# A change to a kernel

A Trainium2 kernel in Tile for eight cores. Each change is traced through the code before it is run; then its result is given, and at the end why.

## The inputs

From the reference program:

~~~python
D_MODEL = 1024
BATCH = 1
SEQ = 256
DEPTH = 2
GRID_W = 64
CTX_LEN = 256
N_HEADS = 8
N_KV_HEADS = 2
HEAD_DIM = 64
GROUP = N_HEADS // N_KV_HEADS
WINDOW = 128
BLOCK = 128
ROPE_BASE = 10000.0
ROPE_FREQS = HEAD_DIM // 4
CONF_W = 256
CONF_K = 31
SC_W = 256
SC_K = 3
FN_W = 256
FN_GROUPS = 4
FN_GROUP_W = FN_W // FN_GROUPS
N_BRANCH = 4
Q_W = N_HEADS * HEAD_DIM
KV_W = N_KV_HEADS * HEAD_DIM
IN_SIZES = (Q_W, KV_W, KV_W, 2 * CONF_W, SC_W, SC_W, SC_W, FN_W, N_BRANCH * D_MODEL)
IN_W = Q_W + 2 * KV_W + 2 * CONF_W + 3 * SC_W + FN_W + N_BRANCH * D_MODEL
D_FF = 2816
FFN_K = 3
EPS = 1e-6
NEG_INF = -1e30
kernel_name = "hybrid_parallel_mixer_dit_block"
_drawn_inputs = setup_float32
def setup_float32(seed: int = 0) -> dict:
    key = jax.random.key(0)
    ks = jax.random.split(key, 25)
    D = D_MODEL
    def nrm(k, shape, s):
        return jax.random.normal(k, shape, jnp.float32) * s
    return {
        "x": nrm(ks[0], (BATCH, SEQ, D), 1.0),
        "c": nrm(ks[1], (BATCH, D), 1.0),
        "ctx": nrm(ks[2], (BATCH, CTX_LEN, D), 1.0),
        "c_ctx": nrm(ks[3], (D,), 1.0),
        "w_ada": nrm(ks[4], (DEPTH, D, 6 * D), 0.5 * D ** -0.5),
        "b_ada": nrm(ks[5], (DEPTH, 6 * D), 0.02),
        "g_mix": 1.0 + nrm(ks[6], (DEPTH, D), 0.02),
        "w_in": nrm(ks[7], (DEPTH, D, IN_W), D ** -0.5),
        "attn_sink": nrm(ks[8], (DEPTH, N_HEADS), 1.0),
        "conf_dw_w": nrm(ks[9], (DEPTH, CONF_K, CONF_W), CONF_K ** -0.5),
        "conf_dw_b": nrm(ks[10], (DEPTH, CONF_W), 0.02),
        "conf_ln_g": 1.0 + nrm(ks[11], (DEPTH, CONF_W), 0.02),
        "conf_ln_b": nrm(ks[12], (DEPTH, CONF_W), 0.02),
        "sc_w": nrm(ks[13], (DEPTH, SC_K, SC_W), SC_K ** -0.5),
        "w_br_attn": nrm(ks[14], (DEPTH, Q_W, D), Q_W ** -0.5),
        "w_br_conf": nrm(ks[15], (DEPTH, CONF_W, D), CONF_W ** -0.5),
        "w_br_sconv": nrm(ks[16], (DEPTH, SC_W, D), SC_W ** -0.5),
        "w_br_fourier": nrm(ks[17], (DEPTH, FN_W, D), FN_W ** -0.5),
        "w_out": nrm(ks[18], (DEPTH, D, D), D ** -0.5),
        "g_ffn": 1.0 + nrm(ks[19], (DEPTH, D), 0.02),
        "w_up": nrm(ks[20], (DEPTH, D, 2 * D_FF), D ** -0.5),
        "ffn_dw_w": nrm(ks[21], (DEPTH, FFN_K, D_FF), FFN_K ** -0.5),
        "ffn_dw_b": nrm(ks[22], (DEPTH, D_FF), 0.02),
        "w_down": nrm(ks[23], (DEPTH, D_FF, D), D_FF ** -0.5),
        "g_final": 1.0 + nrm(ks[24], (D,), 0.02),
    }
def setup_float32(seed=0):
    import zlib
    import numpy as np
    out = dict(_drawn_inputs(seed))
    spreads = {}
    factors = {'ctx': 3.307,
     'g_mix': 4.827,
     'attn_sink': 8.0,
     'conf_dw_b': 64.0,
     'conf_ln_g': 200.0,
     'conf_ln_b': 200.0,
     'g_ffn': 20.199,
     'ffn_dw_b': 29.533,
     'g_final': 23.077}
    for name, (base, spread) in spreads.items():
        noise = np.random.default_rng([zlib.crc32(name.encode()), seed]).standard_normal(out[name].shape)
        drawn = base * np.exp(spread * noise) if base else spread * noise
        out[name] = __import__('jax').numpy.asarray(drawn.astype(out[name].dtype))
    for name, factor in factors.items():
        out[name] = (out[name] * factor).astype(out[name].dtype)
    return out
def setup_inputs():
    return {k: jnp.asarray(v).astype(jnp.bfloat16) for k, v in setup_float32(0).items()}
~~~

## The kernel

This version passes the check below. Parts that the changes do not touch are left out, as marked.

~~~python
import numpy as np
import ml_dtypes
from concourse import mybir
import concourse.bass as bass
bf = mybir.dt.bfloat16
f32 = mybir.dt.float32
i32 = mybir.dt.int32
AF = mybir.ActivationFunctionType
ALU = mybir.AluOpType
AX = mybir.AxisListType
E8 = ("core_a", "core_b", "hbm")
G = [list(range(8))]
EPS = 1e-6
C, X = 0, 1
# ... lines 15 to 32 left out
def const_tables():
    p = np.arange(128)
    ident = np.eye(128)
# ... lines 36 to 52 left out
    ct = (np.cos(tok) / 16.0).reshape(2, 128, 256).transpose(1, 0, 2).reshape(128, 512)
    st = (np.sin(tok) / 16.0).reshape(2, 128, 256).transpose(1, 0, 2).reshape(128, 512)
    shared = np.concatenate(
        [ident, perm, mask0, mask1, rep, np.cos(ang), np.sin(ang), ct, st], axis=1
# ... lines 57 to 65 left out
def kernel(tc, ins, outs):
    nc = tc.nc
    V, S, PE, GP, SP = nc.vector, nc.scalar, nc.tensor, nc.gpsimd, nc.sync
# ... lines 69 to 72 left out
    from contextlib import ExitStack
    with ExitStack() as es:
        W = es.enter_context(tc.sbuf_pool(name="weights", bufs=1))
        A = es.enter_context(tc.sbuf_pool(name="acts", bufs=1))
        T2 = es.enter_context(tc.sbuf_pool(name="temps", bufs=2))
        PS = es.enter_context(tc.psum_pool(name="psmm", bufs=4))
        PQ = es.enter_context(tc.psum_pool(name="pssm", bufs=4))
# ... lines 80 to 83 left out
        def wt(shape, dt=bf, base="w", tag=None):
            n = nm(base)
            return W.tile(shape, dt, name=n, tag=tag if tag is not None else n)
        BUFS = {"h": 4, "yrc": 2, "yrs": 2, "yrf": 2, "yra": 2, "gate": 4, "ex8": 5, "pd": 1,
                "sr": 3, "us": 2, "ysc": 2, "yfn": 2, "ya": 2, "vt": 3, "qT": 2, "kT": 3, "m": 2, "gd": 2,
                "xsnd": 2, "msnd": 2, "ssnd": 2, "yconf": 2, "rb": 2, "s2": 2, "rs": 3}
        def at(shape, dt=bf, base="a"):
            n = nm(base)
# ... lines 92 to 98 stand in the diff
            return PS.tile([128, 512], f32, name=nm("ps"), tag="mm")
        def psq():
            return PQ.tile([128, 512], f32, name=nm("pq"), tag="sm")
        def load(out, in_):
            return SP.dma_start(out=out, in_=in_)
        def loada(out, in_):
            return S.dma_start(out=out, in_=in_)
        ccol = wt([128, 2])
        load(ccol[:, 0:1], ins["c"].rearrange("o p -> p o"))
        loada(ccol[:, 1:2], ins["c_ctx"].rearrange("(p o) -> p o", o=1))
        xt = [at([128, 2, 1024], bf, "h") for _ in range(2)]
        xo = [at([128, 2, 128], bf, "xo") for _ in range(2)]
        src = [ins["ctx"][0], ins["x"][0]]
# ... lines 112 to 121 stand in the diff
        cosr = cst[:, 544:800]
        sinr = cst[:, 800:1056]
        ct = cst[:, 1056:1568].rearrange("p (k t) -> p k t", k=2)
        st = cst[:, 1568:2080].rearrange("p (k t) -> p k t", k=2)
# ... lines 126 to 130 left out
        Win, Wgt, Wbr, Wo, Wup, Wdn = ([None, None] for _ in range(6))
        def load_in(l):
            w = ins["w_in"][l].rearrange("(k p) c -> p k c", p=128)
            Win[l] = wt([128, 8, 416], tag="Win")
# ... lines 135 to 140 left out
            ):
                load(Win[l][:, :, o : o + n], w[:, :, bass.ds(off, n)])
                if l == 0 and o == 352:
                    load_small()
        def load_gt(l):
            w = ins["w_in"][l].rearrange("(k p) c -> p k c", p=128)
            Wgt[l] = wt([128, 8, 4, 128], tag="big0" if l else None)
            for i in (2, 3, 0, 1):
                load(Wgt[l][:, :, i, :], w[:, :, bass.ds(pid * 128 + 2304 + 1024 * i, 128)])
# ... lines 150 to 186 left out
        for s in (C, X):
            load(xo[s][:], src[s].rearrange("(t p) d -> p t d", p=128)[:, :, bass.ds(pid * 128, 128)])
# ... lines 189 to 193 left out
        for i, nme in enumerate(("conf_ln_g", "conf_ln_b")):
# ... lines 195 to 209 left out
        V.tensor_copy(identf[:], ident)
        def rsqrt_cols(ss, n, scale, base="rs"):
            v = tt_([128, n], f32, "msv")
            V.tensor_scalar(v[:], ss, scale, EPS, ALU.mult, ALU.add)
            h = tt_([128, n], i32, "rsh")
            V.tensor_scalar(h[:], v[:].bitcast(i32), 1, None, ALU.arith_shift_right)
            vh = tt_([128, n], f32, "rsv")
            V.tensor_scalar(vh[:], v[:], -0.5, None, ALU.mult)
            y = at([128, n], f32, "rs")
            V.tensor_scalar(y[:].bitcast(i32), h[:], -1, 0x5F3759DF, ALU.mult, ALU.add)
            a = tt_([128, n], f32, "rsa")
            for _ in range(2):
                for t in range(n):
# ... lines 223 to 232 stand in the diff
        def exchange(stream, sends):
            with tc.collective(
                replica_groups=G, shared_outs=[d for d, _, _ in sends], sems=len(sends), stream=stream
            ) as cc:
                incs = []
                for (d, sr, kw), sem in zip(sends, cc.sems):
                    incs.append(cc.remote_dma_broadcast_einops(d, sr, remote_sem=sem, **kw))
                for (d, sr, kw), sem, inc in zip(sends, cc.sems, incs):
                    cc.wait_inc(sem, inc, acquire=[d])
# ... lines 242 to 247 stand in the diff
        V.tensor_scalar(hc_[:], ccol[:], 0.5, None, ALU.mult)
        silc = wt([128, 2])
        V.scalar_tensor_tensor(silc[:], th[:], 1.0, hc_[:], ALU.add, ALU.mult)
        m0 = psq()
        for j in range(16):
            PE.matmul(m0[:, 2 * j : 2 * j + 2], lhsT=ada0[:, 128 * j : 128 * j + 128], rhs=silc[:], start=True, stop=True)
# ... lines 254 to 256 left out
        exchange("m", [(m0r[:], m0s[:], AG)])
        colb = psq()
        PE.matmul(colb[:, 0:96], lhsT=rows_b[:, :], rhs=ident[0:96, 0:96], start=True, stop=True)
        bada = wt([128, 96], f32)
        V.tensor_copy(bada[:], colb[:, 0:96])
        colg = psq()
        PE.matmul(colg[:, 0:16], lhsT=rows_g[:], rhs=ident[0:16, 0:16], start=True, stop=True)
        gmixc = wt([128, 16], f32)
        V.tensor_copy(gmixc[:], colg[:, 0:16])
        gmix = lambda l: gmixc[:, 8 * l : 8 * l + 8]
# ... lines 267 to 273 stand in the diff
            j1 = at([128, 1024], bf, "ex8")
            V.scalar_tensor_tensor(j1[:], xt[s][:, 1, :], 1.0, xt[s][:, 1, :], ALU.mult, ALU.mult, accum_out=ssq[:, 1:2])
            _, y_ = rsqrt_cols(ssq[:], 2, 1.0 / 1024)
            dg0 = tt_([128, 2, 128], bf, "dg0")
# ... lines 278 to 284 stand in the diff
                        PE.matmul(
                            p[:, 256 * kk + 128 * t : 256 * kk + 128 * t + 128],
                            lhsT=xt[s][:, t, 128 * (2 * k2 + kk) : 128 * (2 * k2 + kk) + 128],
# ... lines 288 to 290 left out
        V.tensor_reduce(m0f[:], m0r[:].rearrange("p r j -> p j r"), AX.X, ALU.add)
        m0v = m0f[:].rearrange("p (i s) -> p s i", s=2)
        Amix = [[None, None], [None, None]]
        Bmix = [[None, None], [None, None]]
        Affn = [[None, None], [None, None]]
# ... lines 296 to 302 stand in the diff
            a_ = wt([128, 8], f32)
# ... lines 304 to 310 stand in the diff
                if k % 2 == 0:
                    V.tensor_scalar(hT[0][s][:, k, :], p, a_, b_, ALU.mult, ALU.add)
                else:
                    S.activation(hT[0][s][:, k, :], p, AF.Identity, scale=a_, bias=b_)
        def load_xm(s):
            p = psq()
            for t in range(2):
                PE.matmul(p[:, 128 * t : 128 * t + 128], lhsT=xo[s][:, t, :], rhs=ident, start=True, stop=True)
            S.copy(xm[s][:], p[:, 0:256])
        cvp = psq()
        PE.matmul(cvp[:, 0:16], lhsT=rows_c[:].rearrange("i j c -> i (j c)"), rhs=ident[0:16, 0:16], start=True, stop=True)
        cvc = wt([128, 16], f32)
        V.tensor_scalar(cvc[:], cvp[:, 0:16], 0.5, None, ALU.mult)
        cdg = [wt([128, 8, 32]) for _ in range(2)]
        def mk_cdg(l):
            V.tensor_tensor(
                cdg[l][:], rep.unsqueeze(1).broadcast_to([128, 8, 32]),
                cvc[:, 8 * l : 8 * l + 8].unsqueeze(2).broadcast_to([128, 8, 32]), ALU.mult,
            )
        mk_cdg(0)
        cdp = psq()
        PE.matmul(cdp[0:32, 0:8], lhsT=rows_d[:], rhs=ident[0:8, 0:8], start=True, stop=True)
        cdc = wt([32, 8], f32)
        V.tensor_copy(cdc[:], cdp[0:32, 0:8])
        sdg = wt([32, 6, 32])
        V.tensor_tensor(
            sdg[:], ident[0:32, 0:32].unsqueeze(1).broadcast_to([32, 6, 32]),
            cdc[:, 2:8].unsqueeze(2).broadcast_to([32, 6, 32]), ALU.mult,
# ... lines 339 to 344 left out
        w2 = per[0:64, 8:72]
# ... lines 346 to 363 left out
        def mk_fdg(l):
            for j in range(3):
                n = 128 if j < 2 else 96
                for k in range(3):
                    V.tensor_scalar(fdg[l][0:n, j, k, 0:n], ident[0:n, 0:n], ffc[0:n, j, 3 * l + k : 3 * l + k + 1], None, ALU.mult)
        fbias = lambda l, j, n: ffc[0:n, j, 6 + l : 7 + l]
        full = wt([128, 2, 96], f32)
        def rest_mods(l):
# ... lines 372 to 392 left out
            for s in (C, X):
# ... lines 394 to 402 left out
                V.scalar_tensor_tensor(a_[:], f(4), 1.0, gffn(l), ALU.add, ALU.mult)
                Affn[l][s] = a_
                for v, dst, sc in ((2, gt1, 0.5), (5, gt2, 1.0)):
# ... lines 406 to 408 left out
                    dst[l][s] = g_
        def shift_rows(groups, bb, n):
            t = wt([2, n])
            o = 0
            for fn, wd in groups:
                p = psq()
                for k in range(8):
                    PE.matmul(p[0:2, 0:wd], lhsT=bb[:, k, :], rhs=fn(k), start=(k == 0), stop=(k == 7))
                S.copy(t[:, o : o + wd], p[0:2, 0:wd])
                o += wd
            return t
        def shift_ffn(l):
            return shift_rows([(lambda k: Wup[l][:, k, 0, :], 352), (lambda k: Wup[l][:, k, 1, :], 352)], Bb_ffn[l], 704)
        def shift_in(l):
            return shift_rows(
                [(lambda k: Win[l][:, k, :], 416), (lambda k: Wgt[l][:, k, :, :].rearrange("p g c -> p (g c)"), 512)],
                Bb_mix[l], 928,
            )
        glu = [at([128, 264], bf, "glu") for _ in range(2)]
        cxb = [at([32, 258], bf, "cxb") for _ in range(2)]
        abf = [at([128, 3, 2, 258], bf, "abf") for _ in range(2)]
        stdz = [at([128, 2, 2], bf, "stdz") for _ in range(2)]
        for s in (C, X):
            V.memset(glu[s][:], 0.0)
            V.memset(cxb[s][:], 0.0)
            V.memset(abf[s][:], 0.0)
            V.memset(stdz[s][:], 0.0)
        class Late:
            pass
# ... lines 438 to 444 stand in the diff
            lt = Late()
            ssum = tt_([128, 2], f32, "ssum")
# ... lines 447 to 479 stand in the diff
            else:
# ... lines 481 to 500 stand in the diff
                hi = min(256, 263 - o)
# ... lines 502 to 521 stand in the diff
                r2 = tt_([128, 256], bf, "r2")
                V.tensor_tensor(r1[:], qk[:], cosr, ALU.mult)
# ... lines 524 to 541 stand in the diff
                    cross = s == X and i == 1 - qb
                    PE.matmul(
                        sc_[qb][:, 128 * i : 128 * i + 128], lhsT=qT[:, 128 * qb : 128 * qb + 128],
                        rhs=kt_[:, 128 * b : 128 * b + 128], start=True, stop=not cross,
# ... lines 546 to 635 stand in the diff
            xc = tt_([128, 2, 256], f32, "cxc")
            for h in range(2):
# ... lines 638 to 652 stand in the diff
                S.activation(th[:], xc[:, h, :], AF.Tanh, scale=g_, bias=b_)
# ... lines 654 to 713 stand in the diff
                th = tt_([128, 256], f32, "th32")
                S.activation(th[0:n], pc[0:n, 0:256], AF.Tanh, bias=fbias(l, j, n))
# ... lines 716 to 721 stand in the diff
                for ss in range(2):
                    for j in range(3):
                        n = 128 if j < 2 else 96
                        S_ = 2 * s2 + ss
                        PE.matmul(
                            p[:, 256 * ss : 256 * ss + 256], lhsT=Wdn[l][0:n, j, 128 * S_ : 128 * S_ + 128],
                            rhs=gd[0:n, j, :], start=(j == 0), stop=(j == 2),
                        )
                dst = pd[:, 2 * s2 : 2 * s2 + 2, :].rearrange("p a f -> p (a f)")
                if s2 % 2 == 0:
                    V.tensor_copy(dst, p[:])
                else:
# ... lines 734 to 743 stand in the diff
                "sc": at([128, 2, 256], bf, "yrs"),
                "fn": at([128, 2, 256], bf, "yrf"),
# ... lines 746 to 809 stand in the diff
~~~

## The check

Each version is built for the chip and then run in the instruction-level simulator with its race detector on. The run must end, and the outputs must be finite and agree with the reference within bounds. A version can fail by a data race, a semaphore race, a deadlock, NaN or inf, wrong values, a read of memory that it has not written, or a refusal by the build. The simulator fills memory that was never written with NaN and refuses most reads of bytes that still belong to an earlier tile. Tile gives a tile its slot at its first write; tiles of one tag take their slots in the order in which the code first writes them, while other ready work may be reordered; a deadlock over slots is found when the kernel is built.

## Change 1, to the kernel above

~~~diff
--- before.py
+++ after.py
@@ -92,7 +92,7 @@
             if base in BUFS:
                 return A.tile(shape, dt, name=n, tag=base, bufs=BUFS[base])
             return A.tile(shape, dt, name=n, tag=n)
-        ONE = ("mg1", "mg2", "mg12", "cxc", "csq", "dg", "gl", "scx", "scb", "xsq")
+        ONE = ("mg1", "mg2", "mg12", "cxc", "csq", "dg", "gl", "xsq")
         def tt_(shape, dt, tag):
             return T2.tile(shape, dt, name=nm(tag), tag=tag, bufs=1 if tag in ONE else 2)
         def psum():
@@ -112,10 +112,10 @@
         cst = wt([128, 2080])
         ident = cst[:, 0:128]
         ada0 = wt([128, 2048], tag="big2")
-        loada(xt[C][:], src[C].rearrange("(t p) d -> p t d", p=128))
+        loada(xt[X][:], src[X].rearrange("(t p) d -> p t d", p=128))
         load(cst[:, 0:128], sh_dram[:, 0:128])
         load(ada0[:], ins["w_ada"][0][:, 0:2048])
-        loada(xt[X][:], src[X].rearrange("(t p) d -> p t d", p=128))
+        loada(xt[C][:], src[C].rearrange("(t p) d -> p t d", p=128))
         perm = cst[:, 128:256]
         masks = [cst[:, 256:384], cst[:, 384:512]]
         rep = cst[:, 512:544]
@@ -223,10 +223,12 @@
                     V.scalar_tensor_tensor(a[:, t : t + 1], y[:, t : t + 1], vh[:, t : t + 1], y[:, t : t + 1], ALU.mult, ALU.mult)
                 V.scalar_tensor_tensor(y[:], a[:], 1.5, y[:], ALU.add, ALU.mult)
             return v, y
-        def bcast_rows(y):
+        def bcast_diag(y):
             dg = tt_([128, 2, 128], f32, "dg")
             for t in range(2):
                 V.tensor_scalar(dg[:, t, :], identf[:], y[:, t : t + 1], None, ALU.mult)
+            return dg
+        def bcast_mm(dg):
             pb = psq()
             PE.matmul(pb[:, 0:256], lhsT=onesf[:], rhs=dg[:].rearrange("p t q -> p (t q)"), start=True, stop=True)
             return pb[:, 0:256]
@@ -242,6 +244,8 @@
         AG = dict(repeat="R p f -> S p R f")
         def AGP(h):
             return dict(repeat="R (p h) f -> S (R p) h f", sizes={"h": h})
+        ET = mybir.EngineType
+        es.enter_context(tc.manual_schedule(engines={ET.PE, ET.DVE, ET.Activation, ET.Pool}))
         th = tt_([128, 2], f32, "sil")
         S.activation(th[:], ccol[:], AF.Tanh, scale=0.5)
         hc_ = tt_([128, 2], f32, "silh")
@@ -267,7 +271,7 @@
         xm = [at([128, 256], f32, "xm") for _ in range(2)]
         hT = [[at([128, 8, 256], bf, "h") for _ in range(2)], [None, None]]
         pts_ = [[], []]
-        for s in (C, X):
+        for s in (X, C):
             ssq = tt_([128, 2], f32, "ssq")
             j0 = at([128, 1024], bf, "ex8")
             S.activation(j0[:], xt[s][:, 0, :], AF.Square, accum_out=ssq[:, 0:1])
@@ -278,7 +282,7 @@
             for t in range(2):
                 V.tensor_scalar(dg0[:, t, :], ident, y_[:, t : t + 1], None, ALU.mult)
             for k2 in range(4):
-                p = psum() if s == C else psq()
+                p = psum() if s == X else psq()
                 pts_[s].append(p)
                 for kk in range(2):
                     for t in range(2):
@@ -296,7 +300,7 @@
         gt1 = [[None, None], [None, None]]
         gt2 = [[None, None], [None, None]]
         Bb_mix, Bb_ffn = [None, None], [None, None]
-        for s in (C, X):
+        for s in (X, C):
             si = 1 - s
             b_ = wt([128, 8], f32)
             V.tensor_tensor(b_[:], m0v[:, si, 0:8], bada[:, 0:8], ALU.add)
@@ -304,7 +308,7 @@
             V.scalar_tensor_tensor(a_[:], m0v[:, si, 8:16], 1.0, bada[:, 8:16], ALU.add, ALU.add)
             V.tensor_tensor(a_[:], a_[:], gmix(0), ALU.mult)
             Amix[0][s], Bmix[0][s] = a_, b_
-        for s in (C, X):
+        for s in (X, C):
             for k in range(8):
                 p = pts_[s][k // 2][:, 256 * (k % 2) : 256 * (k % 2) + 256]
                 a_, b_ = Amix[0][s][:, k : k + 1], Bmix[0][s][:, k : k + 1]
@@ -438,7 +442,7 @@
         def arrive(s, sr, xr, A_):
             h = at([128, 8, 256], bf, "h")
             for k in range(8):
-                if k in (2, 5):
+                if k in (2, 4, 7):
                     S.activation(h[:, k, :], xr[:, k, :], AF.Identity, scale=A_[:, k : k + 1])
                 else:
                     V.tensor_scalar(h[:, k, :], xr[:, k, :], A_[:, k : k + 1], None, ALU.mult)
@@ -447,33 +451,34 @@
             V.tensor_reduce(ssum[:], sr[:].rearrange("p r t -> p t r"), AX.X, ALU.add)
             v, y = rsqrt_cols(ssum[:], 2, 1.0 / 1024)
             lt.y = y
+            lt.dg = bcast_diag(y)
             V.tensor_tensor(stdz[s][:, :, 1 - s], v[:], y[:], ALU.mult)
-            pb = bcast_rows(y)
-            rb = at([128, 256], f32, "rb")
-            S.copy(rb[:], pb)
-            lt.rb = rb
+            return h, lt
+        def scales(s, lt):
+            pb = bcast_mm(lt.dg)
             pr = psq()
             for t in range(2):
                 PE.matmul(pr[0:2, 128 * t : 128 * t + 128], lhsT=stdz[s][:, t, :], rhs=ident, start=True, stop=True)
             s2 = at([2, 256], bf, "s2")
             S.copy(s2[:], pr[0:2, 0:256])
+            rb = at([128, 256], f32, "rb")
+            V.tensor_copy(rb[:], pb)
+            lt.rb = rb
             lt.s2 = s2
-            return h, lt
         def proj(p, lhs, h, lt=None, wb=None):
             for k in range(8):
                 PE.matmul(p, lhsT=lhs(k), rhs=h[:, k, :], start=(k == 0), stop=(k == 7 and lt is None))
-            if lt is not None:
+            if lt is not None and wb is not None:
                 PE.matmul(p, lhsT=wb, rhs=lt.s2[:], start=False, stop=True)
-        def proj_tok(p, rhs, h, t, lt=None, wb=None):
-            for k in range(8):
-                PE.matmul(p, lhsT=h[:, k, 128 * t : 128 * t + 128], rhs=rhs(k), start=(k == 0), stop=(k == 7 and lt is None))
-            if lt is not None:
-                PE.matmul(p, lhsT=lt.s2[:, 128 * t : 128 * t + 128], rhs=wb, start=False, stop=True)
         kc_store = [None, None]
         vc_store = [None, None]
-        def values(l, p, lt, h, wb):
+        def values(l, p, h, lt, wb):
             for t in range(2):
-                proj_tok(p[:, 64 * t : 64 * t + 64], lambda k: Win[l][:, k, 352:416], h, t, lt, wb[:, 352:416] if lt else None)
+                o = p[:, 64 * t : 64 * t + 64]
+                for k in range(8):
+                    PE.matmul(o, lhsT=h[:, k, 128 * t : 128 * t + 128], rhs=Win[l][:, k, 352:416], start=(k == 0), stop=(k == 7 and lt is None))
+                if lt is not None:
+                    PE.matmul(o, lhsT=lt.s2[:, 128 * t : 128 * t + 128], rhs=wb[:, 352:416], start=False, stop=True)
             vt = at([128, 2, 64], bf, "vt")
             if lt is None:
                 S.copy(vt[:].rearrange("p t c -> p (t c)"), p[:, 0:128])
@@ -481,20 +486,59 @@
                 for t in range(2):
                     S.activation(vt[:, t, :], p[:, 64 * t : 64 * t + 64], AF.Identity, scale=lt.y[:, t : t + 1])
             return vt
+        def gates(l, h, lt, wb, out):
+            for a, b in ((2, 3), (0, 1)):
+                p = psum()
+                for i, g in enumerate((a, b)):
+                    proj(p[:, 256 * i : 256 * i + 256], lambda k: Wgt[l][:, k, g, :], h, lt, wb[:, 416 + 128 * g : 544 + 128 * g] if lt else None)
+                    if i == 0:
+                        yield
+                gt_ = at([128, 512], bf, "gate")
+                if lt is None:
+                    S.activation(gt_[:], p[:], AF.Tanh, scale=0.5)
+                else:
+                    gl = tt_([128, 512], f32, "gl")
+                    V.tensor_tensor(
+                        gl[:].rearrange("p (a t) -> p a t", a=2), p[:].rearrange("p (a t) -> p a t", a=2),
+                        lt.rb[:].unsqueeze(1).broadcast_to([128, 2, 256]), ALU.mult,
+                    )
+                    S.activation(gt_[:], gl[:], AF.Tanh, scale=0.5)
+                out.append(gt_)
+                yield
         def local(l, s, yr, h, lt=None, wb=None):
-            def pj(p, o, n):
-                proj(p, lambda k: Win[l][:, k, o : o + n], h, lt, wb[:, o : o + n] if lt else None)
-            def late(p, n, dt=f32):
+            def late(p, n):
                 if lt is None:
                     return p
-                t = tt_([128, 256], dt, "lt1")
+                t = tt_([128, 256], f32, "lt1")
                 V.tensor_tensor(t[0:n], p, lt.rb[0:n], ALU.mult)
                 return t[0:n]
-            p = psum()
+            def pj(d_, o, n):
+                proj(d_, lambda k: Win[l][:, k, o : o + n], h, lt)
+            def fin(d_, o, n):
+                if lt is not None:
+                    PE.matmul(d_, lhsT=wb[:, o : o + n], rhs=lt.s2[:], start=False, stop=True)
+            p, pk, p2 = psum(), psum(), psum()
             pj(p[:, 0:256], 0, 128)
+            pj(pk[:, 0:256], 224, 128)
+            if lt is not None:
+                pj(p2[0:96, 0:256], 128, 96)
+                scales(s, lt)
+            fin(p[:, 0:256], 0, 128)
+            fin(pk[:, 0:256], 224, 128)
             p1 = late(p[:, 0:256], 128)
             th = tt_([128, 256], f32, "th32")
             S.activation(th[32:64], p1[0:32], AF.Tanh, scale=0.5)
+            qT = at([64, 256], bf, "qT")
+            kT = at([64, 256], bf, "kT")
+            if s == X:
+                qk = tt_([128, 256], bf, "qk")
+                if lt is None:
+                    S.copy(qk[:], pk[:, 0:256])
+                else:
+                    V.tensor_tensor(qk[:], pk[:, 0:256], lt.rb[:], ALU.mult)
+            else:
+                V.tensor_copy(qT[:], pk[0:64, 0:256])
+                S.copy(kT[:], pk[64:128, 0:256])
             for j in range(4):
                 o = 15 - 8 * j
                 lo = max(0, -o)
@@ -502,20 +546,22 @@
                 V.scalar_tensor_tensor(
                     glu[s][32 * j : 32 * j + 32, o + lo : o + hi], th[32:64, lo:hi], 1.0, p1[32:64, lo:hi], ALU.add, ALU.mult
                 )
-            pj(p[:, 256:512], 224, 128)
-            pc = psq()
-            for i in range(8):
-                PE.matmul(pc[0:32, 0:256], lhsT=cdg[l][:, i, :], rhs=glu[s][:, i : i + 256], start=(i == 0), stop=(i == 7))
-            us = at([32, 256], bf, "us")
-            V.tensor_scalar(us[:], pc[0:32, 0:256], cdc[:, l : l + 1], None, ALU.add)
-            qT = at([64, 256], bf, "qT")
-            kT = at([64, 256], bf, "kT")
+            if lt is None:
+                pj(p2[0:96, 0:256], 128, 96)
+            fin(p2[0:96, 0:256], 128, 96)
+            p2l = late(p2[0:96, 0:256], 96)
+            fT = tt_([64, 256], bf, "fT")
+            S.copy(fT[:], p2l[0:64])
+            xs = tt_([128, 256], f32, "scx")
+            bs = xs[0:32]
+            S.copy(xs[96:128], p2l[64:96])
+            S.copy(bs, p1[64:96])
+            V.tensor_tensor(cxb[s][:, 1:257], p1[96:128], xs[96:128], ALU.mult)
+            vt = values(l, psq(), h, lt, wb)
+            if s == C:
+                kc_store[l], vc_store[l] = kT, vt
+            yield
             if s == X:
-                qk = tt_([128, 256], bf, "qk")
-                if lt is None:
-                    S.copy(qk[:], p[:, 256:512])
-                else:
-                    V.tensor_tensor(qk[:], p[:, 256:512], lt.rb[:], ALU.mult)
                 pr = psq()
                 PE.matmul(pr[:, 0:256], lhsT=perm, rhs=qk[:], start=True, stop=True)
                 r1 = tt_([128, 256], bf, "r1")
@@ -524,18 +570,19 @@
                 V.tensor_tensor(r2[:], pr[:, 0:256], sinr, ALU.mult)
                 V.tensor_tensor(qT[:], r1[0:64, :], r2[0:64, :], ALU.add)
                 V.tensor_tensor(kT[:], r1[64:128, :], r2[64:128, :], ALU.add)
-            else:
-                V.tensor_copy(qT[:], p[0:64, 256:512])
-                S.copy(kT[:], p[64:128, 256:512])
-            p2 = psum()
-            vt = values(l, p2, lt, h, wb)
-            if s == C:
-                kc_store[l], vc_store[l] = kT, vt
+            pc = psq()
+            for i in range(8):
+                PE.matmul(pc[0:32, 0:256], lhsT=cdg[l][:, i, :], rhs=glu[s][:, i : i + 256], start=(i == 0), stop=(i == 7))
+            us = at([32, 256], bf, "us")
+            S.activation(us[:], pc[0:32, 0:256], AF.Identity, bias=cdc[:, l : l + 1])
+            exchange(f"c{s}", [(yr["conf"][:], us[:], AGP(2))])
+            yield
             ya = at([64, 256], bf, "ya")
             keys = [(kc_store[l], vc_store[l], 0), (kc_store[l], vc_store[l], 1)]
             if s == X:
                 keys = [(kT, vt, 0), (kT, vt, 1)] + keys
             nk = len(keys)
+            pes, dens, esks = [], [], []
             sc_ = [psq() for _ in range(2)]
             for qb in range(2):
                 for i, (kt_, _, b) in enumerate(keys):
@@ -546,90 +593,74 @@
                     )
                     if cross:
                         PE.matmul(sc_[qb][:, 128 * i : 128 * i + 128], lhsT=ident, rhs=masks[qb], start=False, stop=True)
-            pj(p2[0:96, 256:512], 128, 96)
-            p2l = late(p2[0:96, 256:512], 96)
-            fT = tt_([64, 256], bf, "fT")
-            S.copy(fT[:], p2l[0:64])
-            xs = tt_([128, 256], f32, "scx")
-            bs = tt_([32, 256], f32, "scb")
-            S.copy(xs[96:128], p2l[64:96])
-            S.copy(bs[:], p1[64:96])
-            V.tensor_tensor(cxb[s][:, 1:257], p1[96:128], xs[96:128], ALU.mult)
-            dgrs, pes = [], []
             for qb in range(2):
                 ps_ = sc_[qb]
                 mx = tt_([128, 1], f32, "mx")
                 V.reduce_max(mx[:], ps_[:, 0 : 128 * nk], axis=AX.X)
                 nmx = tt_([128, 1], f32, "nmx")
                 V.tensor_scalar(nmx[:], mx[:], -0.125, nsink[:, l : l + 1], ALU.mult, ALU.min)
-                pe_ = tt_([128, 512], bf, "pexp")
-                den = tt_([128, 1], f32, "den")
+                pe_ = tt_([128, 128 * nk], bf, f"pexp{s}")
+                den = tt_([128, 1], f32, f"den{s}")
                 S.activation(pe_[:, 0 : 128 * nk], ps_[:, 0 : 128 * nk], AF.Exp, scale=0.125, bias=nmx[:], accum_out=den[:])
-                esk = tt_([128, 1], f32, "esk")
+                esk = tt_([128, 1], f32, f"esk{s}")
                 S.activation(esk[:], sinkf[:, l : l + 1], AF.Exp, bias=nmx[:])
-                V.tensor_tensor(den[:], den[:], esk[:], ALU.add)
-                dgr = tt_([128, 128], bf, "dgr")
-                V.reciprocal(den[:], den[:])
-                V.tensor_scalar(dgr[:], ident, den[:], None, ALU.mult)
-                dgrs.append(dgr)
                 pes.append(pe_)
-            py = psq()
-            for qb in range(2):
-                pT = psq()
-                for i in range(nk):
-                    PE.matmul(pT[:, 128 * i : 128 * i + 128], lhsT=pes[qb][:, 128 * i : 128 * i + 128], rhs=dgrs[qb][:], start=True, stop=True)
-                pts = tt_([128, 512], bf, "pts")
-                if qb == 0:
-                    V.tensor_copy(pts[:, 0 : 128 * nk], pT[:, 0 : 128 * nk])
-                else:
-                    S.copy(pts[:, 0 : 128 * nk], pT[:, 0 : 128 * nk])
-                for i, (_, vt_, b) in enumerate(keys):
-                    PE.matmul(py[0:64, 128 * qb : 128 * qb + 128], lhsT=vt_[:, b, :], rhs=pts[:, 128 * i : 128 * i + 128], start=(i == 0), stop=(i == nk - 1))
-            V.tensor_copy(ya[:], py[0:64, 0:256])
+                dens.append(den)
+                esks.append(esk)
+            yield
             pf = psq()
             for t in range(2):
                 PE.matmul(pf[:, 64 * t : 64 * t + 64], lhsT=fT[:, 128 * t : 128 * t + 128], rhs=w2, start=True, stop=True)
             fw = tt_([128, 2, 64], bf, "fw")
+            pc2 = psq()
+            for i in range(3):
+                PE.matmul(pc2[0:32, 0:256], lhsT=sdg[:, 3 * l + i, :], rhs=cxb[s][:, i : i + 256], start=(i == 0), stop=(i == 2))
+            ysc = at([32, 256], bf, "ysc")
             V.tensor_copy(fw[:].rearrange("p t c -> p (t c)"), pf[:, 0:128])
+            dgrs = []
+            for qb in range(2):
+                den = dens[qb]
+                V.tensor_tensor(den[:], den[:], esks[qb][:], ALU.add)
+                V.reciprocal(den[:], den[:])
+                dgr = tt_([128, 128], bf, f"dgr{s}")
+                V.tensor_scalar(dgr[:], ident, den[:], None, ALU.mult)
+                dgrs.append(dgr)
+            V.tensor_tensor(ysc[:], pc2[0:32, 0:256], bs, ALU.mult)
+            yield
             n_ = 0
             for half, tab in ((0, ct), (1, st)):
                 for t in range(2):
                     PE.matmul(pf[0:32, 256:512], lhsT=fw[:, t, 32 * half : 32 * half + 32], rhs=tab[:, t, :], start=(n_ == 0), stop=(n_ == 3))
                     n_ += 1
             yfn = at([32, 256], bf, "yfn")
+            ptss = []
+            for qb in range(2):
+                pT = psq()
+                for i in range(nk):
+                    PE.matmul(pT[:, 128 * i : 128 * i + 128], lhsT=pes[qb][:, 128 * i : 128 * i + 128], rhs=dgrs[qb][:], start=True, stop=True)
+                pts = tt_([128, 128 * nk], bf, f"pts{s}")
+                if qb == 0:
+                    V.tensor_copy(pts[:, 0 : 128 * nk], pT[:, 0 : 128 * nk])
+                else:
+                    S.copy(pts[:, 0 : 128 * nk], pT[:, 0 : 128 * nk])
+                ptss.append(pts)
             S.copy(yfn[:], pf[0:32, 256:512])
-            pc2 = psq()
-            for i in range(3):
-                PE.matmul(pc2[0:32, 0:256], lhsT=sdg[:, 3 * l + i, :], rhs=cxb[s][:, i : i + 256], start=(i == 0), stop=(i == 2))
-            ysc = at([32, 256], bf, "ysc")
-            V.tensor_tensor(ysc[:], pc2[0:32, 0:256], bs[:], ALU.mult)
-            gts = []
-            for a, b in ((2, 3), (0, 1)):
-                p = psum()
-                for i, g in enumerate((a, b)):
-                    proj(p[:, 256 * i : 256 * i + 256], lambda k: Wgt[l][:, k, g, :], h, lt, wb[:, 416 + 128 * g : 544 + 128 * g] if lt else None)
-                gt_ = at([128, 512], bf, "gate")
-                if lt is None:
-                    S.activation(gt_[:], p[:], AF.Tanh, scale=0.5)
-                else:
-                    gl = tt_([128, 512], f32, "gl")
-                    V.tensor_tensor(
-                        gl[:].rearrange("p (a t) -> p a t", a=2), p[:].rearrange("p (a t) -> p a t", a=2),
-                        lt.rb[:].unsqueeze(1).broadcast_to([128, 2, 256]), ALU.mult,
-                    )
-                    S.activation(gt_[:], gl[:], AF.Tanh, scale=0.5)
-                gts.append(gt_)
+            yield
+            py = psq()
+            for qb in range(2):
+                for i, (_, vt_, b) in enumerate(keys):
+                    PE.matmul(py[0:64, 128 * qb : 128 * qb + 128], lhsT=vt_[:, b, :], rhs=ptss[qb][:, 128 * i : 128 * i + 128], start=(i == 0), stop=(i == nk - 1))
+            V.tensor_copy(ya[:], py[0:64, 0:256])
             exchange(
                 s,
                 [
-                    (yr["conf"][:], us[:], AGP(2)),
                     (yr["sc"][:], ysc[:], AGP(2)),
                     (yr["fn"][:], yfn[:], AGP(2)),
                     (yr["attn"][:], ya[:], AGP(4)),
                 ],
             )
-            return gts
-        def conf_norm(l, u):
+            yield
+        def conf_norm(l, u, out):
             pm = psq()
             for h in range(2):
                 PE.matmul(pm[:, 0:256], lhsT=ones256, rhs=u[:, h, :], start=(h == 0), stop=(h == 1))
@@ -638,15 +669,19 @@
                 V.tensor_tensor(xc[:, h, :], u[:, h, :], pm[:, 0:256], ALU.subtract)
             sq = tt_([128, 2, 256], bf, "csq")
             S.activation(sq[:].rearrange("p h f -> p (h f)"), xc[:].rearrange("p h f -> p (h f)"), AF.Square)
+            yield
             pv = psq()
             for t in range(2):
                 for h in range(2):
                     PE.matmul(pv[:, t : t + 1], lhsT=sq[:, h, 128 * t : 128 * t + 128], rhs=ones[:, 0:1], start=(h == 0), stop=(h == 1))
             _, y_ = rsqrt_cols(pv[:, 0:2], 2, 1.0 / 256)
-            pb = bcast_rows(y_)
+            dg = bcast_diag(y_)
+            yield
+            pb = bcast_mm(dg)
             yc = at([128, 2, 256], bf, "yconf")
             for h in range(2):
                 V.tensor_tensor(xc[:, h, :], xc[:, h, :], pb, ALU.mult)
+            for h in range(2):
                 g_ = lnh[:, 2 * l + h : 2 * l + h + 1]
                 b_ = lnh[:, 4 + 2 * l + h : 5 + 2 * l + h]
                 th = tt_([128, 256], f32, "th32")
@@ -654,60 +689,80 @@
                 vv = tt_([128, 256], f32, "v32")
                 V.tensor_scalar(vv[:], xc[:, h, :], g_, b_, ALU.mult, ALU.add)
                 V.scalar_tensor_tensor(yc[:, h, :], th[:], 1.0, vv[:], ALU.add, ALU.mult)
-            return yc
+            out.append(yc)
+            yield
         def send_x(s, po, g, xr, sr):
             snd = at([128, 256], bf, "xsnd")
             V.scalar_tensor_tensor(snd[:], po, g[:], xm[s][:], ALU.mult, ALU.add)
-            V.scalar_tensor_tensor(xm[s][:], po, g[:], xm[s][:], ALU.mult, ALU.add)
             sq = tt_([128, 256], bf, "xsq")
             S.activation(sq[:], snd[:], AF.Square)
+            V.scalar_tensor_tensor(xm[s][:], po, g[:], xm[s][:], ALU.mult, ALU.add)
+            yield
             pq = psq()
             for t in range(2):
                 PE.matmul(pq[:, t : t + 1], lhsT=sq[:, 128 * t : 128 * t + 128], rhs=ones[:, 0:1], start=True, stop=True)
             ss = at([128, 2], f32, "ssnd")
             V.tensor_copy(ss[:], pq[:, 0:2])
             exchange(s, [(xr[:], snd[:], AG), (sr[:], ss[:], AG)])
+            yield
         def merge(l, s, yr, gts, xr, sr):
+            ycs = []
+            cn = conf_norm(l, yr["conf"], ycs)
+            next(cn)
+            yield
+            next(cn)
+            yield
+            next(cn)
             z1 = psum()
             for h in range(2):
                 PE.matmul(z1[:, 0:256], lhsT=Wbr[l][:, 6 + h, :], rhs=yr["sc"][:, h, :], start=(h == 0), stop=(h == 1))
             for h in range(2):
                 PE.matmul(z1[:, 256:512], lhsT=Wbr[l][:, 8 + h, :], rhs=yr["fn"][:, h, :], start=(h == 0), stop=(h == 1))
-            yc = conf_norm(l, yr["conf"])
-            z2 = psum()
-            for h in range(2):
-                PE.matmul(z2[:, 256:512], lhsT=Wbr[l][:, 4 + h, :], rhs=yc[:, h, :], start=(h == 0), stop=(h == 1))
-            for h in range(4):
-                PE.matmul(z2[:, 0:256], lhsT=Wbr[l][:, h, :], rhs=yr["attn"][:, h, :], start=(h == 0), stop=(h == 3))
             t1 = tt_([128, 512], f32, "mg1")
             V.scalar_tensor_tensor(t1[:], gts[0][:], 1.0, z1[:], ALU.add, ALU.mult)
             t12 = tt_([128, 256], f32, "mg12")
             V.tensor_tensor(t12[:], t1[:, 0:256], t1[:, 256:512], ALU.add)
+            yield
+            yc = ycs[0]
+            z2 = psum()
+            for h in range(4):
+                PE.matmul(z2[:, 0:256], lhsT=Wbr[l][:, h, :], rhs=yr["attn"][:, h, :], start=(h == 0), stop=(h == 3))
+            for h in range(2):
+                PE.matmul(z2[:, 256:512], lhsT=Wbr[l][:, 4 + h, :], rhs=yc[:, h, :], start=(h == 0), stop=(h == 1))
             t2 = tt_([128, 512], f32, "mg2")
+            V.scalar_tensor_tensor(t2[:, 0:256], gts[1][:, 0:256], 1.0, z2[:, 0:256], ALU.add, ALU.mult)
+            V.tensor_tensor(t12[:], t12[:], t2[:, 0:256], ALU.add)
             V.scalar_tensor_tensor(t2[:, 256:512], gts[1][:, 256:512], 1.0, z2[:, 256:512], ALU.add, ALU.mult)
-            V.tensor_tensor(t12[:], t12[:], t2[:, 256:512], ALU.add)
-            V.scalar_tensor_tensor(t2[:, 0:256], gts[1][:, 0:256], 1.0, z2[:, 0:256], ALU.add, ALU.mult)
             m_ = at([128, 256], bf, "m")
-            V.tensor_tensor(m_[:], t12[:], t2[:, 0:256], ALU.add)
+            V.tensor_tensor(m_[:], t12[:], t2[:, 256:512], ALU.add)
             mr = at([128, 8, 256], bf, "ex8")
             exchange(s, [(mr[:], m_[:], AG)])
+            yield
             po = psum()
             for k in range(8):
                 PE.matmul(po[:, 0:256], lhsT=Wo[l][:, k, :], rhs=mr[:, k, :], start=(k == 0), stop=(k == 7))
-            send_x(s, po[:, 0:256], gt1[l][s], xr, sr)
+            yield from send_x(s, po[:, 0:256], gt1[l][s], xr, sr)
         def ffn(l, s, xr_in, sr_in, wb, xr_out, sr_out):
             h, lt = arrive(s, sr_in, xr_in, Affn[l][s])
             gd = at([128, 3, 256], bf, "gd")
-            for j in range(3):
+            ps = []
+            def wcols(j):
+                return 128 if j < 2 else 96
+            def up(j):
+                n = wcols(j)
+                pair = [psum(), psum()]
+                for v in range(2):
+                    proj(pair[v][0:n, 0:256], lambda k: Wup[l][:, k, v, 128 * j : 128 * j + n], h, lt)
+                ps.append(pair)
+            def fin(j):
+                n = wcols(j)
+                for v in range(2):
+                    p = ps[j][v][0:n, 0:256]
+                    PE.matmul(p, lhsT=wb[:, 352 * v + 128 * j : 352 * v + 128 * j + n], rhs=lt.s2[:], start=False, stop=True)
+                for v in range(2):
+                    V.tensor_tensor(abf[s][0:n, j, v, 1:257], ps[j][v][0:n, 0:256], lt.rb[0:n], ALU.mult)
+            def conv(j):
                 n = 128 if j < 2 else 96
-                p = psum()
-                for v in range(2):
-                    proj(p[0:n, 256 * v : 256 * v + 256], lambda k: Wup[l][:, k, v, 128 * j : 128 * j + n], h, lt,
-                         wb[:, 352 * v + 128 * j : 352 * v + 128 * j + n])
-                V.tensor_tensor(
-                    abf[s][0:n, j, :, 1:257], p[0:n].rearrange("p (a t) -> p a t", a=2),
-                    lt.rb[0:n].unsqueeze(1).broadcast_to([n, 2, 256]), ALU.mult,
-                )
                 pc = psq()
                 for k in range(3):
                     PE.matmul(pc[0:n, 0:256], lhsT=fdg[l][0:n, j, k, 0:n], rhs=abf[s][0:n, j, 0, k : k + 256], start=(k == 0), stop=(k == 2))
@@ -716,6 +771,20 @@
                 u = tt_([128, 256], f32, "v32")
                 V.scalar_tensor_tensor(u[0:n], pc[0:n, 0:256], fbias(l, j, n), abf[s][0:n, j, 1, 1:257], ALU.add, ALU.mult)
                 V.scalar_tensor_tensor(gd[0:n, j, :], th[0:n], 1.0, u[0:n], ALU.add, ALU.mult)
+            up(0)
+            up(1)
+            yield
+            scales(s, lt)
+            fin(0)
+            fin(1)
+            up(2)
+            conv(0)
+            yield
+            fin(2)
+            conv(1)
+            yield
+            conv(2)
+            yield
             pd = at([128, 8, 256], bf, "pd")
             for s2 in range(4):
                 p = psum()
@@ -734,10 +803,23 @@
                     S.copy(dst, p[:])
             rc = at([128, 8, 256], bf, "ex8")
             exchange(s, [(rc[:], pd[:], dict(rearrange="R p S f -> S p R f"))])
+            yield
             po = psum()
             for k in range(8):
                 PE.matmul(po[:, 0:256], lhsT=ident, rhs=rc[:, k, :], start=(k == 0), stop=(k == 7))
-            send_x(s, po[:, 0:256], gt2[l][s], xr_out, sr_out)
+            yield from send_x(s, po[:, 0:256], gt2[l][s], xr_out, sr_out)
+        def ctx_kv(r2c, wb):
+            hC, ltC = arrive(C, r2c[1], r2c[0], Amix[1][C])
+            p = psum()
+            proj(p[0:64, 0:256], lambda k: Win[1][:, k, 288:352], hC, ltC)
+            yield
+            scales(C, ltC)
+            PE.matmul(p[0:64, 0:256], lhsT=wb[:, 288:352], rhs=ltC.s2[:], start=False, stop=True)
+            kc1 = at([64, 256], bf, "kT")
+            V.tensor_tensor(kc1[:], p[0:64, 0:256], ltC.rb[0:64], ALU.mult)
+            vc1 = values(1, psum(), hC, ltC, wb)
+            kc_store[1], vc_store[1] = kc1, vc1
+            yield
         def mk_yr():
             return {
                 "conf": at([128, 2, 256], bf, "yrc"),
@@ -746,64 +828,80 @@
                 "attn": at([128, 4, 256], bf, "yra"),
             }
         mx_ = lambda: (at([128, 8, 256], bf, "ex8"), at([128, 8, 2], f32, "sr"))
-        r1, r2 = [None, None], [None, None]
+        def go(*gens):
+            for g in gens:
+                next(g, None)
         yrs = [mk_yr() for _ in range(2)]
-        g0 = [None, None]
-        g0[C] = local(0, C, yrs[C], hT[0][C])
-        g0[X] = local(0, X, yrs[X], hT[0][X])
+        g0 = [[], []]
+        lX = local(0, X, yrs[X], hT[0][X])
+        lC = local(0, C, yrs[C], hT[0][C])
+        gX = gates(0, hT[0][X], None, None, g0[X])
+        gC = gates(0, hT[0][C], None, None, g0[C])
+        go(lX, lC, lX, lC, lX, gX, lC, lX, gX, lX, lC, lX, lC, gX, lC, gX)
         more_params()
+        load_xm(X)
         load_xm(C)
-        load_xm(X)
+        rX, rC = mx_(), mx_()
+        mX = merge(0, X, yrs[X], g0[X], *rX)
+        mC = merge(0, C, yrs[C], g0[C], *rC)
+        go(mX, gC, mX, gC)
+        mk_fdg(0)
+        go(mX, gC, mX)
         rest_mods(0)
-        mk_fdg(0)
+        go(gC, mC, mX, mC)
         load_in(1)
         load_gt(1)
-        r1[C] = mx_()
-        merge(0, C, yrs[C], g0[C], *r1[C])
-        r1[X] = mx_()
-        merge(0, X, yrs[X], g0[X], *r1[X])
+        go(mX, mC)
         wbf0 = shift_ffn(0)
+        go(mC)
         rest_mods(1)
         load_ffn(1)
         load_br(1)
-        r2[C] = mx_()
-        ffn(0, C, r1[C][0], r1[C][1], wbf0, *r2[C])
-        r2[X] = mx_()
-        ffn(0, X, r1[X][0], r1[X][1], wbf0, *r2[X])
+        qX, qC = mx_(), mx_()
+        fX = ffn(0, X, rX[0], rX[1], wbf0, *qX)
+        go(mC, fX, mC, fX, fX, fX, fX)
+        fC = ffn(0, C, rC[0], rC[1], wbf0, *qC)
+        go(fC, fC, fX, fC, fX, fC)
         mk_fdg(1)
         mk_cdg(1)
         wbi1 = shift_in(1)
+        go(fC)
+        hX, ltX = arrive(X, qX[1], qX[0], Amix[1][X])
+        yr1 = mk_yr()
+        g1 = []
+        lX = local(1, X, yr1, hX, ltX, wbi1)
+        gX = gates(1, hX, ltX, wbi1, g1)
+        go(lX, fC, lX, fC)
         wbf1 = shift_ffn(1)
-        hC, ltC = arrive(C, r2[C][1], r2[C][0], Amix[1][C])
-        p = psum()
-        proj(p[0:64, 256:512], lambda k: Win[1][:, k, 288:352], hC, ltC, wbi1[:, 288:352])
-        kc1 = at([64, 256], bf, "kT")
-        V.tensor_tensor(kc1[:], p[0:64, 256:512], ltC.rb[0:64], ALU.mult)
-        vc1 = values(1, p, ltC, hC, wbi1)
-        kc_store[1], vc_store[1] = kc1, vc1
-        hX, ltX = arrive(X, r2[X][1], r2[X][0], Amix[1][X])
-        yr1 = mk_yr()
-        g1 = local(1, X, yr1, hX, ltX, wbi1)
+        kv = ctx_kv(qC, wbi1)
+        go(gX, kv, gX, kv, lX, gX, lX, gX, lX, lX)
         r3 = mx_()
         r4 = mx_()
-        merge(1, X, yr1, g1, *r3)
-        ffn(1, X, r3[0], r3[1], wbf1, *r4)
+        mX = merge(1, X, yr1, g1, *r3)
+        go(mX, mX, mX, mX, mX, mX)
+        fX = ffn(1, X, r3[0], r3[1], wbf1, *r4)
+        go(fX, fX, fX, fX, fX)
         gfd = wt([128, 8, 128])
         for k in range(8):
             V.tensor_scalar(gfd[:, k, :], ident, gfin[:, k : k + 1], None, ALU.mult)
+        go(fX, fX)
         ssum = tt_([128, 2], f32, "ssum")
-        V.tensor_reduce(ssum[:], r4[1][:].rearrange("p r t -> p t r"), AX.X, ALU.add)
-        _, y_ = rsqrt_cols(ssum[:], 2, 1.0 / 1024)
         ot = at([128, 2, 1024], bf, "h")
+        ps = []
         for t in range(2):
             for hf in range(2):
                 p = psum()
                 for kk in range(4):
                     k = 4 * hf + kk
                     PE.matmul(p[:, 128 * kk : 128 * kk + 128], lhsT=r4[0][:, k, 128 * t : 128 * t + 128], rhs=gfd[:, k, :], start=True, stop=True)
+                ps.append(p)
+        V.tensor_reduce(ssum[:], r4[1][:].rearrange("p r t -> p t r"), AX.X, ALU.add)
+        _, y_ = rsqrt_cols(ssum[:], 2, 1.0 / 1024)
+        for t in range(2):
+            for hf in range(2):
                 dst = ot[:, t, 512 * hf : 512 * hf + 512]
                 if hf == 0:
-                    V.tensor_scalar(dst, p[:], y_[:, t : t + 1], None, ALU.mult)
+                    V.tensor_scalar(dst, ps[2 * t + hf][:], y_[:, t : t + 1], None, ALU.mult)
                 else:
-                    S.activation(dst, p[:], AF.Identity, scale=y_[:, t : t + 1])
+                    S.activation(dst, ps[2 * t + hf][:], AF.Identity, scale=y_[:, t : t + 1])
             SP.dma_start(out=outs[0][0, 128 * t : 128 * t + 128, :], in_=ot[:, t, :])
~~~

### Trace

1. The diff, hunk by hunk.
 - `ONE` loses "scx" and "scb"; scx gets two slots.
 - `xt[X]` loads before `xt[C]`.
 - `bcast_rows` is split into `bcast_diag` (tag dg, one slot) and `bcast_mm` (tag sm).
 - `tc.manual_schedule` covers PE, DVE, Activation and Pool.
 - X goes before C; X transposes take the mm banks, C the sm banks.
 - `arrive` loses the broadcast; `scales` writes s2 and rb.
 - `proj` can leave a group open; `values` takes its matmuls inline; `gates`, `local`, `conf_norm`, `send_x`, `merge`, `ffn` and `ctx_kv` become generators.
 - conf gets its own exchange on stream `f"c{s}"`; pexp, den, esk, dgr, pts get tags per stream.
 - `go` interleaves the generators; the tail fills four banks before evacuating them.

2. With four engines in written order, the main question is whether a tile's first write waits for a slot whose last reader is written later on such an engine. Each tag is taken in turn, after counting the generator steps.

3. `local` yields six times, `gates` four. The first `go` is lX, lC, lX, lC, lX, gX, lC, lX, gX, lX, lC, lX, lC, gX, lC, gX: lX six, lC six, gX four. `merge` yields after each of two `next(cn)`, after t12, after the mr exchange, and twice through `send_x`: six. mX gets 2+2+1+1 = 6; mC gets 2+1+1+2 = 6; gC gets 2+1+1 = 4. `ffn` yields seven times: fX 5+2, fC 4+1+2. Layer 1: lX 2+4, kv 2, gX 4, mX 6, fX 5+2. All generators reach their last exchange.

4. Names set late. lX step 3 reads `kc_store[0]`, set in lC step 1, which is second in the call. In layer 1 `kc_store[1]` is set in kv step 2, and `go(gX, kv, gX, kv, lX, ...)` puts lX step 3 after it. `gts[0]` of C is read in mC step 3; gC ends at the head of `go(gC, mC, mX, mC)`. `gt1[0][X]` is read in mX step 5, after `rest_mods(0)`. `wbf0` exists before fX, `wbi1` before lX of layer 1. `load_xm` precedes both merges.

5. Tag mm, four banks. Layer 0 `local` takes p, pk, p2 and reads all three before its first yield, so lC follows freely. A half-filled gates bank held over a yield leaves three; z1, z2 and po each need one. `ffn` step 1 does `up(0)` and `up(1)`: four banks held. Could mC step 6, run between fX steps 1 and 2, want one? It uses `pq = psq()` only. mC step 5's po is read by V before fX starts. In fX step 2, `fin(0)` and `fin(1)` read four banks before `up(2)` takes two; both the matmuls and the V reads stand ahead in their queues. fC step 2 ends with two held; fX step 6 takes a third for po. lX of layer 1 takes three after fC step 5 has emptied its pd banks. The tail's four banks come after po has been read. The count never exceeds four with a later reader.

6. Tag sm, four banks. C transposes hold all four until the hT loop, and `cvp = psq()` is written after that loop. m0, colb and colg are taken earlier; colb and colg are visibly copied first, m0's evacuation is in left-out lines. pf is held from lX step 4 to 5; two pT join it, three in all. lC's pf comes after lX's step 5, then py makes two. `scales` holds pb and pr. This fits.

7. Tag dg has one slot and is now held from `arrive` to `scales`. Does another `bcast_diag` stand between? fX1, mC6, fX2: mC6 makes none, and mC's own dg (step 2) is consumed in step 3. fC1 and fC2 adjoin. hX's arrive is followed by lX1, which calls `scales`. kv1, gX, kv2: gX makes none. The conf_norm pair in layer 1 has only mX steps. So `lt.dg = bcast_diag(y)` is always consumed before the next dg write.

8. Other single or short tags. cxc, csq, mg1, mg2, mg12: mX has finished step 4 before mC begins step 1. xsq: mX step 6 precedes mC step 5. s2 and rb (two slots): fX is done with both in step 3; fC's are used in steps 2 and 3; lX's last until gX ends, and kv's take the other slot. ex8 (five): at most rC, rX and one mr or rc together. h (four): xt and hT fill four; fX's h finds the xt slots read out. kT and vt (three): layer 0's are dead by layer 1. scx: bs now lives in `xs[0:32]` until ysc; X and C each have a slot, and layer 1's write comes later.

9. Accumulation groups. Open groups p, pk, p2 and the up pairs each own a bank, so no other `start=True` clears their bits. `fin` closes with `start=False, stop=True` before V reads. `proj` with lt None stops at k=7, and `fin` then does nothing. `gates` completes its left half before its right half starts; clearing bits leaves the data, as the Trainium skill's PSUM page states. pf's second group starts after fw was copied, since its matmuls read fw.

10. Operands. `S.activation(us, ..., bias=cdc[:, l:l+1])` has a [32,1] fp32 bias for 32 partitions. In `cxb`, both V inputs start at 96; in glu, both at 32; ysc reads pc2 and `bs` at 0. `rb` moves from S to V, PSUM to SBUF. No GpSimd instruction touches PSUM. `send_x` writes snd and then xm, both reading the old xm in V order.

11. Moved loads. `load_br(1)` now precedes mC step 5, which reads `Wo[0]`. If Wo shares a one-slot tag, the new load waits for that matmul; SP is not among the scheduled engines, and that matmul needs nothing from the new load. The bodies of `load_br` and `load_ffn` are left out, so an issue from Activation cannot be seen. `mk_fdg(0)` now precedes `rest_mods(0)`; ffc's writes are in left-out lines too.

12. Exchanges. conf on "c1" and "c0" writes yrc, and `acquire=[d]` stands before conf_norm reads it. The other three stay on stream s. All cores run one order, and each send's producer is written earlier. The separate stream therefore adds no visible cycle.

13. Space: pexp +1024, pts +1024, dgr +512, scx +1024 less scb's 1024, plus a few columns: about 2.5 KiB. The whole total cannot be formed.

14. No fault follows from the printed lines. The riskiest new access is the dg slot held over yields under fixed order, closed by `pb = bcast_mm(lt.dg)` before any later diagonal. What remains is a slot cycle through unseen weight loads. The forecast is a pass.

Verdict before the run: it passes the check (chance of passing: 75 in 100).

### Result

The version passed the check.

## Why change 1 passed

A near version deadlocked:

~~~text
concourse.bass_interp.DeadlockException: Deadlock detected!
Tile scb130_568 (needed by I-570, InstTensorCopy from kernel.py::576) is waiting for a slot of tag 'scb' of pool 'temps' (bufs=1); all of that tag's slots are held by scb125_545.
Tile pq158_637 (needed by I-638, InstMatmult from kernel.py::612) is waiting for a slot of tag 'sm' of pool 'pssm' (bufs=4); all of that tag's slots are held by pq132_573, pq133_574, pq146_613, pq147_614.
Tile w249_1033 (needed by I-1034, InstDMACopy from kernel.py::103) is waiting for a slot of tag 'big0' of pool 'weights' (bufs=1); all of that tag's slots are held by w17_136.
[cut]
~~~

From that version to this one (the hunks that bear on the fault; 7 others are left out):

~~~diff
--- before.py
+++ after.py
@@ -93,5 +93,5 @@
                 return A.tile(shape, dt, name=n, tag=base, bufs=BUFS[base])
             return A.tile(shape, dt, name=n, tag=n)
-        ONE = ("mg1", "mg2", "mg12", "cxc", "csq", "dg", "gl", "scx", "scb", "xsq")
+        ONE = ("mg1", "mg2", "mg12", "cxc", "csq", "dg", "gl", "xsq")
         def tt_(shape, dt, tag):
             return T2.tile(shape, dt, name=nm(tag), tag=tag, bufs=1 if tag in ONE else 2)
@@ -547,9 +547,18 @@
                     glu[s][32 * j : 32 * j + 32, o + lo : o + hi], th[32:64, lo:hi], 1.0, p1[32:64, lo:hi], ALU.add, ALU.mult
                 )
-            vt = values_ev(p2, lt, wb)
+            if lt is None:
+                pj(p2[0:96, 0:256], 128, 96)
+            fin(p2[0:96, 0:256], 128, 96)
+            p2l = late(p2[0:96, 0:256], 96)
+            fT = tt_([64, 256], bf, "fT")
+            S.copy(fT[:], p2l[0:64])
+            xs = tt_([128, 256], f32, "scx")
+            bs = xs[0:32]
+            S.copy(xs[96:128], p2l[64:96])
+            S.copy(bs, p1[64:96])
+            V.tensor_tensor(cxb[s][:, 1:257], p1[96:128], xs[96:128], ALU.mult)
+            vt = values(l, psq(), h, lt, wb)
             if s == C:
                 kc_store[l], vc_store[l] = kT, vt
-            d_, o, n = groups[2]
-            proj(d_, lambda k: Win[l][:, k, o : o + n], h, lt, wb[:, o : o + n] if lt else None)
             yield
             if s == X:
@@ -568,12 +577,4 @@
             S.activation(us[:], pc[0:32, 0:256], AF.Identity, bias=cdc[:, l : l + 1])
             exchange(f"c{s}", [(yr["conf"][:], us[:], AGP(2))])
-            p2l = late(p2[0:96, 256:512], 96)
-            fT = tt_([64, 256], bf, "fT")
-            S.copy(fT[:], p2l[0:64])
-            xs = tt_([128, 256], f32, "scx")
-            bs = tt_([32, 256], f32, "scb")
-            S.copy(xs[96:128], p2l[64:96])
-            S.copy(bs[:], p1[64:96])
-            V.tensor_tensor(cxb[s][:, 1:257], p1[96:128], xs[96:128], ALU.mult)
             yield
             ya = at([64, 256], bf, "ya")
@@ -622,8 +623,8 @@
                 V.tensor_tensor(den[:], den[:], esks[qb][:], ALU.add)
                 V.reciprocal(den[:], den[:])
-                dgr = tt_([128, 128], bf, "dgr")
+                dgr = tt_([128, 128], bf, f"dgr{s}")
                 V.tensor_scalar(dgr[:], ident, den[:], None, ALU.mult)
                 dgrs.append(dgr)
-            V.tensor_tensor(ysc[:], pc2[0:32, 0:256], bs[:], ALU.mult)
+            V.tensor_tensor(ysc[:], pc2[0:32, 0:256], bs, ALU.mult)
             yield
             n_ = 0
~~~

Under `manual_schedule` the Activation queue keeps written order, so a slot wait there must not depend on later Activation work.

The near run shows the break. `scb` had one slot, and `S.copy(bs[:], p1[64:96])` stood in each stream's second step. The first `go` runs lX, lC, lX, lC, lX. X's tile `scb125_545` is freed by X's `ysc` product, in its fourth step, written on V behind `V.tensor_tensor(den[:], den[:], esks[qb][:], ALU.add)`. That needs X's Exp activations of the third step, which stand on S behind C's copy I-570, and I-570 waits for the slot.

The other two waits in the message likely follow. The four `sm` tiles are likely both streams' score banks, not released because the Exps that read them are stuck, so X's `pf` matmul I-638 finds none. The `big0` load likely waits for readers of `w17_136` that stand behind the blocked queues; that tile is made in left-out lines, and it is not layer 0's `Wgt`, which `tag="big0" if l else None` keeps out of the tag.

Here `bs = xs[0:32]`, and "scx" is out of `ONE`, so X and C have a slot each. C's copy, now in the first step, waits for no later read of X's tile. Layer 1's tile is written after both layer 0 reads.

The rule comes from the code's ordering and the message.

On a chip. No chip run of this version is shown, and a pass in the simulator leaves that open.

The trace in hindsight. The forecast was right. Step 8 decided it: "X and C each have a slot", which is what the near version lacked. Step 3's step counts hold when recounted.

Step 8 is false in "at most rC, rX and one mr or rc together": qX, written by fX's last step, lives beside fC's rc until `arrive(X, qX[1], ...)`. Only two slots are then in use, within the five.

Step 14 ranks the dg slot as the riskiest new access; the near run does not bear that ranking out, since its message names `scb`, not `dg`.

The pass settles, for the check, the doubts over unseen loads in steps 11 and 14, the unformed space total in step 13, and m0's left-out evacuation in step 6.

To carry over. When generators of two streams are interleaved under a fixed engine order, check for each temporary held across yields that its tag has a slot per stream. Otherwise, trace whether the read freeing the slot depends on work queued behind the blocked write.
